# A change to a kernel

A Trainium2 kernel in Tile. Each change is traced through the code before it is run; then its result is given, and at the end why.

## The inputs

From the reference program:

~~~python
D_MODEL = 1024
BATCH = 1
SEQ = 1024
DEPTH = 1
D_FF = 2816
SSM_WIDTH = 512
SSM_GROUP = 16
SSM_GROUPS = SSM_WIDTH // SSM_GROUP
SSM_STATE = 64
DT_MIN = 1e-3
DT_MAX = 1e-1
ATT_HEADS = 8
ATT_HEAD_DIM = 64
ATT_WIDTH = ATT_HEADS * ATT_HEAD_DIM
GRID_W = 64
WIN_H = 8
WIN_W = 16
IN_COLS = SSM_WIDTH + 3 * ATT_WIDTH + 2 * D_MODEL
SPLITS = (SSM_WIDTH,
          SSM_WIDTH + ATT_WIDTH,
          SSM_WIDTH + 2 * ATT_WIDTH,
          SSM_WIDTH + 3 * ATT_WIDTH,
          SSM_WIDTH + 3 * ATT_WIDTH + D_MODEL)
EPS = 1e-6
NEG_INF = -1e30
kernel_name = "hybrid_s5_natten_macaron_encoder"
~~~

The reference program's inputs, by name, type and shape:

~~~text
x: float32 [1, 1024, 1024]
ffn1_norm: float32 [1, 1024]
ffn1_w_gate: float32 [1, 1024, 2816]
ffn1_w_up: float32 [1, 1024, 2816]
ffn1_w_down: float32 [1, 2816, 1024]
mix_norm: float32 [1, 1024]
w_in: float32 [1, 1024, 4096]
ssm_a_re_fwd: float32 [1, 32, 64]
ssm_a_im_fwd: float32 [1, 32, 64]
ssm_log_dt_fwd: float32 [1, 32]
ssm_b_re_fwd: float32 [1, 32, 64, 16]
ssm_b_im_fwd: float32 [1, 32, 64, 16]
ssm_c_re_fwd: float32 [1, 32, 16, 64]
ssm_c_im_fwd: float32 [1, 32, 16, 64]
ssm_a_re_bwd: float32 [1, 32, 64]
ssm_a_im_bwd: float32 [1, 32, 64]
ssm_log_dt_bwd: float32 [1, 32]
ssm_b_re_bwd: float32 [1, 32, 64, 16]
ssm_b_im_bwd: float32 [1, 32, 64, 16]
ssm_c_re_bwd: float32 [1, 32, 16, 64]
ssm_c_im_bwd: float32 [1, 32, 16, 64]
ssm_d: float32 [1, 512]
ssm_w_glu: float32 [1, 512, 512]
ssm_b_glu: float32 [1, 512]
att_rpb: float32 [1, 8, 15, 31]
w_branch_ssm: float32 [1, 512, 1024]
w_branch_att: float32 [1, 512, 1024]
w_out: float32 [1, 1024, 1024]
ffn2_norm: float32 [1, 1024]
ffn2_w_gate: float32 [1, 1024, 2816]
ffn2_w_up: float32 [1, 1024, 2816]
ffn2_w_down: float32 [1, 2816, 1024]
final_norm: float32 [1024]
~~~

## The kernel

This version passes the check below. Parts that the changes do not touch are left out, as marked.

~~~python
import itertools
import math
import concourse.bass as bass
import concourse.tile as tile
from concourse import mybir
F32 = mybir.dt.float32
F32R = mybir.dt.float32r
I32 = mybir.dt.int32
AF = mybir.ActivationFunctionType
ALU = mybir.AluOpType
PSUM = bass.MemoryType.PSUM
DRAM = bass.MemoryType.DRAM
P = 128
KD = 8
NT = 1024
HALF = 512
NF = 22
BLOCKS = [2, 2, 3, 3, 3, 3, 3, 3]
EPS = 1e-6
BIG = 1e30
G1, GM, G2, GF, DS, BG = 0, 8, 16, 24, 32, 36
NVEC = 40
WHOLE = slice(0, HALF)
NG = 32
NB = 16
RL = 240
PACE = 6
PHASE = 0
FILL = (36, 6, 6)
RATE = (0, 2, 4, 4, 4, 2)
FETCH = 17
GLU = 22
LATE = 29
GELU = (12, 8)
LEAD = (40,110)
def hs(half):
    return slice(half * HALF, half * HALF + HALF)
class Weights:
    def __init__(self, nc, pool):
        self.nc, self.pool = nc, pool
        self.units, self.loaded, self.split, self.at = [], 0, 0, 0
        self.raw, self.parts = {}, {}
    def plan(self, src):
        self.units.append(src)
    def load(self, upto):
        while self.loaded < min(upto, len(self.units)):
            src = self.units[self.loaded]
            n = src.shape[1]
            raw = self.pool.tile([P, 1024], F32, tag="wr", name="wr", bufs=3)
            if len(src.shape) == 3:
                n *= src.shape[2]
                self.nc.sync.dma_start(out=raw[:, :n].rearrange("p (d c) -> p d c", d=src.shape[1]), in_=src)
            else:
                self.nc.sync.dma_start(out=raw[:, :n], in_=src)
            self.raw[self.loaded] = (raw, n)
            self.loaded += 1
    def _split(self, upto):
        nc = self.nc
        while self.split < min(upto, len(self.units)):
            self.load(self.split + 1)
            raw, n = self.raw.pop(self.split)
            hi = self.pool.tile([P, 1024], F32R, tag="wh", name="wh", bufs=4)
            lo = self.pool.tile([P, 1024], F32R, tag="wl", name="wl", bufs=4)
            cuts = [0, P, n] if self.split < 2 else [0, n]
            for a, b in zip(cuts, cuts[1:]):
                nc.scalar.copy(hi[:, a:b], raw[:, a:b])
                nc.vector.tensor_tensor(
                    out=lo[:, a:b], in0=raw[:, a:b], in1=hi[:, a:b].bitcast(F32), op=ALU.subtract
                )
            self.parts[self.split] = (hi, lo)
            self.split += 1
            self.load(self.split + 3)
    def next(self, ahead=2):
        self._split(self.at + 1 + ahead)
        got = self.parts.pop(self.at)
        self.at += 1
        return got
class Body:
    def __init__(self, nc, tc, a, out, dbg=None):
        self.nc, self.tc, self.a, self.out, self.dbg = nc, tc, a, out, dbg or {}
    def mm(self, out, lhsT, rhs, start=True, stop=True):
        self.nc.tensor.matmul(out, lhsT, rhs, start=start, stop=stop)
    def bank(self, name="ps"):
        return self.psum.tile([P, HALF], F32, tag="ps", name=name, bufs=8)
    def pair(self, dt, name, pool=None, tag="b"):
        pool = pool or self.big
        return [pool.tile([P, HALF], dt, tag=tag, name=f"{name}{i}") for i in (0, 1)]
    def square_add(self, st, h, eng=None):
        nc, n = self.nc, h.shape[1]
        if "acc" not in st:
            st["acc"] = self.const.tile([P, HALF], F32, tag="acc", name="acc", bufs=2)
            nc.scalar.activation(out=st["acc"][:, :n], in_=h, func=AF.Square)
        else:
            sq = self.const.tile([P, HALF], F32, tag="sq", name="sq", bufs=2)
            nc.scalar.activation(out=sq[:, :n], in_=h, func=AF.Square)
            acc = st["acc"][:, :n]
            (eng or nc.gpsimd).tensor_tensor(out=acc, in0=acc, in1=sq[:, :n], op=ALU.add)
    def rsqrt(self, y, ps, t, m):
        nc = self.nc
        nc.scalar.activation(out=t, in_=ps, func=AF.Sqrt, bias=self.eps[:, 0:1])
        nc.vector.tensor_scalar(out=m, in0=ps, scalar1=EPS, scalar2=None, op0=ALU.add)
        nc.vector.reciprocal(y, t)
        nc.vector.tensor_tensor(out=t, in0=y, in1=y, op=ALU.mult)
        nc.vector.scalar_tensor_tensor(out=t, in0=t, scalar=-0.5, in1=m, op0=ALU.mult, op1=ALU.mult)
        nc.vector.scalar_tensor_tensor(out=y, in0=t, scalar=1.5, in1=y, op0=ALU.add, op1=ALU.mult)
    def rstd(self, st, half, then=None, n=HALF, keep=True):
        nc = self.nc
        ps, m = self.bank(), n // P
        for t in range(m):
            self.mm(ps[:, 2 * t : 2 * t + 2], st["acc"][:, t * P : t * P + P], self.ones[:, 0:2])
        new = lambda x: self.const.tile([P, 8], F32, tag=x, name=x, bufs=2)
        y = self.rt[half] = new("rt")
        self.rsqrt(y[:, : 2 * m], ps[:, : 2 * m], new("rtt")[:, : 2 * m], new("rtm")[:, : 2 * m])
        diag = self.const.tile([P, HALF], F32, tag="sq", name="diag", bufs=2)
        for t in range(m):
            nc.vector.tensor_scalar(
                out=diag[:, t * P : t * P + P], in0=self.ident, scalar1=y[:, 2 * t : 2 * t + 1], scalar2=float(NT),
                op0=ALU.mult, op1=ALU.mult,
            )
        def spread():
            ps = self.bank()
            self.mm(ps[:, :n], self.ones, diag[:, :n])
            if keep:
                self.rs[half] = self.const.tile([P, HALF], F32, tag="rs", name="rs", bufs=2)
                nc.scalar.copy(self.rs[half][:, :n], ps[:, :n])
            if then:
                then(self.rs[half] if keep else ps)
        self.defer(1, spread)
    def enter(self, h, k, half, gcol, u, pool, tag):
        nc = self.nc
        n = 16 if tag == "act" else None
        hi = pool.tile([P, HALF], F32R, tag=tag, name="uh", bufs=n)
        lo = pool.tile([P, HALF], F32R, tag=tag, name="ul", bufs=n)
        g = self.vecs[:, gcol + k : gcol + k + 1]
        nc.scalar.activation(out=hi, in_=h[k][half], func=AF.Copy, scale=g)
        nc.vector.scalar_tensor_tensor(
            out=lo, in0=h[k][half], scalar=g, in1=hi.bitcast(F32), op0=ALU.mult, op1=ALU.subtract
        )
        u[0][k][half], u[1][k][half] = hi, lo
    def new_u(self):
        return [[None, None] for _ in range(KD)], [[None, None] for _ in range(KD)]
    def defer(self, n, fn):
        self.later.append([n, fn])
    def poke(self):
        for item in list(self.later):
            item[0] -= 1
            if item[0] <= 0:
                self.later.remove(item)
                item[1]()
    def split(self, hi, lo, x):
        self.nc.scalar.copy(hi, x)
        self.nc.vector.tensor_tensor(out=lo, in0=x, in1=hi.bitcast(F32), op=ALU.subtract)
    def normed(self, h, gcol, u, place):
        sts = [{}, {}]
        def parts(d, half):
            self.enter(h, d, half, gcol, u, *place[half])
        def done(d, half):
            if half == 0 and d:
                parts(d - 1, 0)
            self.square_add(sts[half], h[d][half])
            if d == KD - 1:
                if half == 0:
                    parts(d, 0)
                else:
                    for k in range(KD):
                        parts(k, 1)
                self.defer(2, lambda: self.rstd(sts[half], half))
        done.sts = sts
        return done
    def passes(self, banks, w, cols, xh, xl, ks, halves=(0, 1), first=True, last=True):
        wh, wl = w
        n = len(ks)
        for part, xs in ((wh, (xh, xl)), (wl, (xh,))):
            for i, k in enumerate(ks):
                for j, x in enumerate(xs):
                    for half in halves:
                        st = first and part is wh and i == 0 and j == 0
                        sp = last and part is wl and i == n - 1
                        self.mm(banks[half], part[:, cols(i)], x[k][half], st, sp)
                        yield
    def run(self, gen):
        for _ in gen:
            pass
    def plan_ffn(self, W, wg, wu, wd):
        f0, pend = 0, []
        for n in BLOCKS:
            for i in range(n):
                W.plan(wg[f0 + i])
                W.plan(wu[f0 + i])
                if i == (f0 == BLOCKS[0]):
                    for src in pend:
                        W.plan(src)
            cols = slice(f0 * 256, (f0 + n) * 256)
            pend = [wd[d][:, cols] for d in range(4)] if n > 1 else [wd[:, :, cols].rearrange("d p c -> p d c")]
            f0 += n
        for src in pend:
            W.plan(src)
    def ffn(self, h, uh, ul, done, side, spans, fresh=False):
        nc, W = self.nc, self.W
        tile_f = {}
        col = lambda i: slice(i * P, i * P + P)
        def evac(f, gate, up, half):
            sg = self.tmp.tile([P, HALF], F32, tag="t1", name="sg", bufs=2)
            a = self.tmp.tile([P, HALF], F32, tag="t2", name="a", bufs=2)
            nc.vector.tensor_tensor(out=sg, in0=gate, in1=self.rs[half], op=ALU.mult)
            nc.scalar.activation(out=sg, in_=sg, func=AF.Silu)
            nc.vector.tensor_tensor(out=a, in0=up, in1=self.rs[half], op=ALU.mult)
            nc.vector.tensor_tensor(out=a, in0=a, in1=sg, op=ALU.mult)
            self.split(tile_f[f][0][half], tile_f[f][1][half], a)
        held, ended = [], []
        def settle():
            while held:
                evac(*held.pop(0))
        def gate_up(f):
            tile_f[f] = (self.pair(F32R, "ah"), self.pair(F32R, "al"))
            wg = W.next()
            wu = W.next() if f == 0 and fresh else None
            for halves in ((0,), (1,)) if f < 1 + fresh else ((0, 1),):
                g = {half: self.bank() for half in halves}
                u = None
                if wu and halves == (0,):
                    u = {0: self.bank()}
                    for k in range(KD):
                        for banks, w in ((g, wg), (u, wu)):
                            self.run(self.passes(banks, w, lambda i: col(k), uh, ul, [k], halves, k == 0, k == KD - 1))
                else:
                    self.run(self.passes(g, wg, col, uh, ul, range(KD), halves))
                self.poke()
                if f == 1 and halves == (1,):
                    settle()
                wu = wu or W.next()
                if not u:
                    u = {half: self.bank() for half in halves}
                    self.run(self.passes(u, wu, col, uh, ul, range(KD), halves))
                self.poke()
                held.extend((f, g[half], u[half], half) for half in halves)
            if f == 0 and not fresh:
                while self.later:
                    self.poke()
            if f or not fresh:
                settle()
            side()
        def last_down(f0, n):
            units = []
            for at, (half, sl) in enumerate(spans):
                xh, xl = ([{half: tile_f[f0 + i][j][half][:, sl]} for i in range(n)] for j in (0, 1))
                for dp in range(4):
                    if at == 0:
                        units.append(W.next(min(2, 3 - dp)))
                    while ended:
                        done(*ended.pop(0))
                    parts = (range(n - 1), range(n - 1, n)) if at == dp == 0 else (range(n),)
                    banks = [self.bank()[:, : sl.stop - sl.start] for _ in (0, 1)]
# ... lines 254 to 257 left out
                    for d in (0, 1):
# ... lines 259 to 261 left out
                        ended.append((2 * dp + d, half, sl))
                    if at == len(spans) - 1:
                        W._split(W.at + dp + 1)
                    self.poke()
                    side()
            while ended:
                done(*ended.pop(0))
        def down(f0, n):
            xh = [tile_f[f0 + i][0] for i in range(n)]
            xl = [tile_f[f0 + i][1] for i in range(n)]
            for dp in range(4):
                w = W.next() if n > 1 or dp == 0 else w
                o = 0 if n > 1 else dp * 256
                for d in (0, 1):
# ... lines 276 to 286 left out
        for n in BLOCKS:
            for i in range(n):
                gate_up(f0 + i)
                if i == (f0 == BLOCKS[0]) and prev:
                    down(*prev)
            prev = (f0, n)
            f0 += n
        last_down(*prev)
    def ssm_params(self, pool, keep):
        nc = self.nc
        raw = pool.tile([P, 3, NG], F32, name="sraw")
        nc.sync.dma_start(out=raw, in_=self.a["ssm_p"])
        are, aim, ldt = raw[:, 0, :], raw[:, 1, :], raw[:, 2, :]
        count = [0]
        def new():
            count[0] += 1
            return pool.tile([P, NG], F32, tag="sp", name=f"sp{count[0]}", bufs=14)
        def tt(x, y, op, out=None):
            out = new() if out is None else out
            nc.vector.tensor_tensor(out=out, in0=x, in1=y, op=op)
            return out
        def ts(x, s1, op0, s2=None, op1=None, out=None):
            out = new() if out is None else out
            if op1 is None:
                nc.vector.tensor_scalar(out=out, in0=x, scalar1=s1, scalar2=None, op0=op0)
            else:
                nc.vector.tensor_scalar(out=out, in0=x, scalar1=s1, scalar2=s2, op0=op0, op1=op1)
            return out
        def stt(x, s, y, op0, op1, out=None):
            out = new() if out is None else out
            nc.vector.scalar_tensor_tensor(out=out, in0=x, scalar=s, in1=y, op0=op0, op1=op1)
            return out
        MAGIC = 12582912.0
        def nearest(x, scale):
            n = ts(x, scale, ALU.mult, MAGIC, ALU.add)
            return ts(n, MAGIC, ALU.subtract, out=n)
        def exp(x):
# ... lines 324 to 335 left out
            e = pool.tile([P, NG], I32, tag="se", name="se", bufs=1)
# ... lines 337 to 378 left out
        L = pool.tile([P, 2, 9, NG], F32, name="lpow")
        def cmul(o, x, y, n):
            t = pool.tile([P, 4, NG], F32, tag="sc", name="sc", bufs=2)
            u = pool.tile([P, 4, NG], F32, tag="sc", name="sc", bufs=2)
            t, u = t[:, :n], u[:, :n]
            tt(x[0], y[0], ALU.mult, out=t)
            tt(x[1], y[1], ALU.mult, out=u)
            tt(t, u, ALU.subtract, out=o[0])
            tt(x[0], y[1], ALU.mult, out=t)
            tt(x[1], y[0], ALU.mult, out=u)
            tt(t, u, ALU.add, out=o[1])
        def lam(k, n=1):
            return (L[:, 0, k : k + n, :], L[:, 1, k : k + n, :])
        def wide(k, n):
            return tuple(x.to_broadcast([P, n, NG]) for x in lam(k))
# ... lines 394 to 406 left out
        self.f = keep.tile([P, 2, NG], F32, name="sf")
# ... lines 408 to 410 left out
        tt(ni, are, ALU.mult, out=u)
# ... lines 412 to 415 left out
        self.rho = keep.tile([P, NG], F32, name="rho")
# ... lines 417 to 419 left out
        self.rot = keep.tile([P, 7, 2, NG], F32, name="rot")
# ... lines 421 to 427 left out
        self.PW = keep.tile([P, 2, 8, NG], F32, name="pw")
        self.PO = keep.tile([P, 2, 8, NG], F32, name="po")
# ... lines 430 to 435 left out
    def ssm_k0(self, q):
        nc, pool = self.nc, self.ssm
        gs = slice(8 * q, 8 * q + 8)
        bc = pool.tile([P, 8, 64], F32, name="k0bc", bufs=1)
        nc.sync.dma_start(out=bc, in_=self.a["ssm_bc"][:, gs, :])
        yield
        bb = pool.tile([P, 4, P], F32, name="k0bb", bufs=1)
        t = pool.tile([P, P], F32, tag="lt", name="k0t", bufs=1)
# ... lines 444 to 450 left out
        ps = self.bank()[:, :P]
        self.mm(ps, bb[:, 0], bb[:, 2], True, False)
        self.mm(ps, bb[:, 1], bb[:, 3], False, True)
        o = pool.tile([P, P], F32, name="k0o", bufs=1)
# ... lines 455 to 461 left out
    def bbar(self, ore, oim, bc, gs, t, eng):
        n = bc.shape[1]
        fr = self.f[:, 0, gs].unsqueeze(2).to_broadcast([P, n, 16])
        fi = self.f[:, 1, gs].unsqueeze(2).to_broadcast([P, n, 16])
        br, bi = bc[:, :, 0:16], bc[:, :, 16:32]
        m = lambda o, x, y, op: eng.tensor_tensor(out=o, in0=x, in1=y, op=op)
        m(ore, br, fr, ALU.mult)
        m(t, bi, fi, ALU.mult)
        m(ore, ore, t, ALU.subtract)
        m(oim, bi, fr, ALU.mult)
        m(t, br, fi, ALU.mult)
        m(oim, oim, t, ALU.add)
    def load_bc(self, b):
        self.bc = self.ssm.tile([P, 2, 64], F32, tag="bc", name="bc", bufs=2)
        self.nc.sync.dma_start(out=self.bc, in_=self.a["ssm_bc"][:, 2 * b : 2 * b + 2, :])
    def ssm_prep(self, b):
        nc, pool, st = self.nc, self.ssm, {}
# ... lines 479 to 482 left out
        pad = pool.tile([P, 2, 2, 2, 16], F32, tag="pad", name="pad", bufs=1)
        bb = pool.tile([P, 2, 2, 16], F32, tag="bb", name="bb", bufs=1)
        t = pool.tile([P, 2, 16], F32, tag="bt", name="bt", bufs=1)
# ... lines 486 to 491 left out
        nci = pool.tile([P, 2, 16], F32, tag="nci", name="nci", bufs=1)
# ... lines 493 to 496 left out
        le = pool.tile([P, 2, 2, 8, 16], F32, tag="le", name="le", bufs=1)
        lo = pool.tile([P, 2, 2, 8, 16], F32, tag="lo", name="lo", bufs=4)
# ... lines 499 to 503 left out
        ):
            t = pool.tile([P, 2, 8, 16], F32, tag=tag, name=tag, bufs=1)
# ... lines 506 to 511 left out
        st.update(pad=pad, le=le, lo=lo)
        self.ss[b] = st
    def ssm_table(self, b):
        nc, pool, st = self.nc, self.ssm, self.ss[b]
        m = lambda o, x, y, op: nc.vector.tensor_tensor(out=o, in0=x, in1=y, op=op)
        if b % 2 == 0:
            tab = self.tab = pool.tile([P, 2, 4, P], F32, tag="tab", name="tab", bufs=1)
# ... lines 519 to 521 left out
            for i in range(7):
# ... lines 523 to 525 left out
                y = pool.tile([P, 2, 4, 64], F32, tag="tb", name="ty", bufs=1)[:, :, :, 0:n]
# ... lines 527 to 532 left out
    def ssm_operands(self, b):
        nc, pool, st = self.nc, self.ssm, self.ss[b]
        ps = self.bank()
# ... lines 536 to 539 left out
        let = pool.tile([P, 2, 2, P], F32, tag="let", name="let", bufs=2)
        nc.scalar.copy(let.rearrange("p a b c -> p (a b c)"), ps)
        st["let"] = let
        ps = self.bank()[0:32, 0 : 2 * P]
# ... lines 544 to 552 left out
        o = pool.tile([32, 2, P], F32, tag="ko", name="ko", bufs=1)
# ... lines 554 to 557 left out
    def ssm_loads(self, b):
        nc, pool, st = self.nc, self.ssm, self.ss[b]
        st["m"] = pool.tile([P, 2, P], F32, tag="mm", name="sm", bufs=3)
        st["u"] = pool.tile([P, 2, P], F32, tag="su", name="su", bufs=3)
        nc.sync.dma_start(out=st["u"], in_=self.zs[b])
        for g in (0, 1):
            src = bass.AP(
                tensor=self.rows.tensor, offset=self.rows.offset + (2 * b + g) * 16 * RL, ap=[[16, 8], [RL, 16], [1, P]]
            )
            nc.sync.dma_start(out=st["m"][:, g], in_=src)
    def ssm_enter(self, b):
        nc, pool, st = self.nc, self.ssm, self.ss[b]
        ps = self.bank().rearrange("p (c g j) -> p c g j", c=2, g=2)
        for c in (0, 1):
            for g in (0, 1):
                self.mm(ps[:, c, g], st["let"][:, c, g], st["u"][:, g])
        e = pool.tile([P, 2, 2, P], F32, tag="ev", name="ev", bufs=1)
        nc.scalar.copy(e[0:64], ps[0:64])
        nc.scalar.copy(e[64:128].rearrange("p c g j -> p (c g) j"), ps[64:128].rearrange("p c g j -> p (c g) j")[:, :, ::-1])
        st["e"] = e
    def rotate(self, x, st):
        nc, pool = self.nc, self.ssm
        tab, gs = st["tab"]
        c = tab[:, 0, gs, :].rearrange("p g j -> p (g j)")
        s = tab[:, 1, gs, :].rearrange("p g j -> p (g j)")
        ta = pool.tile([P, 2, 2 * P], F32, tag="ta", name="ta", bufs=1)
        tb = pool.tile([P, 2, 2 * P], F32, tag="tb", name="tb", bufs=1)
        xx = x.rearrange("p c g j -> p c (g j)")
        nc.vector.tensor_tensor(out=ta, in0=xx, in1=c.unsqueeze(1).to_broadcast([P, 2, 2 * P]), op=ALU.mult)
        nc.vector.tensor_tensor(out=tb, in0=xx, in1=s.unsqueeze(1).to_broadcast([P, 2, 2 * P]), op=ALU.mult)
        return ta, tb
    def ssm_scan(self, b):
        nc, pool, st = self.nc, self.ssm, self.ss[b]
        ta, tb = self.rotate(st["e"], st)
        yield
        w = pool.tile([P, 2, 2, P], F32, tag="ev", name="ww", bufs=1)
# ... lines 594 to 614 left out
    def ssm_leave(self, b):
        nc, pool, st = self.nc, self.ssm, self.ss.pop(b)
        ps = self.bank()[:, 0 : 2 * P]
        for g in (0, 1):
# ... lines 619 to 622 left out
        y = pool.tile([P, 2, P], F32, tag="sy", name="sy", bufs=1)
# ... lines 624 to 627 left out
    def ssm_steps(self):
        self.sx = self.ssm.tile([P, 2, 2, P], F32, name="sx", bufs=1)
# ... lines 630 to 633 left out
        for n in range(NB + 4):
# ... lines 635 to 648 left out
            if 0 <= n - 1 < NB:
                self.ssm_operands(n - 1)
            if n == 1 or (n % 4 == 0 and 0 < n < NB):
                next(k0[n // 4])
            yield
            if n < NB:
                self.ssm_prep(n)
            if n % 4 == 2 and n // 4 < 3:
                next(k0[n // 4 + 1])
            if n == 0 or (n % 4 == 3 and n // 4 < 3):
                next(k0[(n + 1) // 4])
            yield
# ... lines 661 to 676 left out
        for i in range(8):
            W.plan(a["w_br"][i])
        for i in range(16):
            W.plan(a["w_out"][i % 8])
    def ssm_inputs(self, u, pool, side):
        nc, W = self.nc, self.W
        col = lambda i: slice(i * P, i * P + P)
        view = lambda x: x.rearrange("p (c s r) -> p c s r", c=4, s=8)
        waiting = []
        def leave(c, banks):
            z = pool.tile([P, NT], F32, tag="z", name="z", bufs=2)
            zv = z.rearrange("p (s r c) -> p c s r", s=8, r=16)
            for half in (0, 1):
                src, rs = view(banks[half]), view(self.rs[half])
                nc.vector.tensor_tensor(
                    out=zv[:, 4 * half : 4 * half + 4], in0=src[:, :, ::-1], in1=rs[:, :, ::-1], op=ALU.mult
                )
            for b in range(4):
                for g in (0, 1):
                    o = 32 * b + 16 * g
                    nc.sync.dma_start(
                        out=self.zs[4 * c + b].rearrange("(s c) g j -> g c s j", s=8)[g],
                        in_=z[o : o + 16].rearrange("p (s j) -> p s j", s=8),
                    )
        for c in range(4):
            w = W.next()
            banks = {}
            for halves in ((0,), (1,)) if c == 0 else ((0, 1),):
                banks.update({half: self.bank() for half in halves})
                self.run(self.passes(banks, w, col, *u, range(KD), halves))
                self.poke()
            waiting.append((c, banks))
            if c:
                while self.later:
                    self.poke()
                while waiting:
                    leave(*waiting.pop(0))
            side()
    def gates(self, u):
        nc, W = self.nc, self.W
        for c in range(16):
            w = W.next()
            banks = [self.bank(), self.bank()]
            yield from self.passes(banks, w, lambda i: slice(i * P, i * P + P), *u, range(KD))
            for half in (0, 1):
                g = self.ssm.tile([P, HALF], F32, tag="g", name="g", bufs=2)
                nc.scalar.copy(g, banks[half])
                nc.sync.dma_start(out=self.gs[c, :, hs(half)], in_=g)
    def values(self, u, V):
        nc, W = self.nc, self.W
        for half in (0, 1):
            banks = [self.bank() for _ in range(4)]
            for q in range(4):
                wh, wl = W.next()
                for part, xs in ((wh, u), (wl, u[:1])):
                    for i in (0, 1):
                        k = 2 * q + i
                        for j, x in enumerate(xs):
                            for t in range(4):
                                self.mm(
                                    banks[t], x[k][half][:, t * P : t * P + P], part[:, i * HALF : i * HALF + HALF],
                                    k == 0 and j == 0 and part is wh, k == KD - 1 and part is wl,
                                )
                                yield
            for t in range(4):
                v = self.big.tile([P, HALF], F32, tag="b", name="V")
                nc.scalar.activation(out=v, in_=banks[t], func=AF.Copy, scale=self.rt[half][:, 2 * t : 2 * t + 1])
                V.append(v)
    def heads(self, u):
        nc, W = self.nc, self.W
        box = {}
        def queries_keys(hp, own, stage):
            got = []
            for which in (0, 1):
                w = W.next()
                banks = [self.bank(), self.bank()]
                if hp == 3 and which:
                    for k in range(KD):
                        yield from self.passes(
                            banks, w, lambda i: slice(k * P, k * P + P), *u, [k], (0, 1), k == 0, k == KD - 1
                        )
                else:
                    yield from self.passes(banks, w, lambda i: slice(i * P, i * P + P), *u, range(KD))
                place = (self.big, "b", None) if own else (self.mix, "qk", 8)
                hi, lo = ([place[0].tile([P, HALF], F32R, tag=place[1], name="qk", bufs=place[2]) for _ in (0, 1)] for _ in (0, 1))
                scale = 1.0 if which else -0.125
                for half in (0, 1):
                    t = stage.tile([P, HALF], F32, tag="st", name="qt", bufs=4)
                    nc.vector.tensor_tensor(out=t, in0=banks[half], in1=self.rs[half], op=ALU.mult)
                    nc.scalar.activation(out=hi[half], in_=t, func=AF.Copy, scale=scale)
                    nc.vector.scalar_tensor_tensor(
                        out=lo[half], in0=t, scalar=scale, in1=hi[half].bitcast(F32), op0=ALU.mult, op1=ALU.subtract
                    )
                got.append((hi, lo))
            box[hp] = got
        return queries_keys, box
    def attend(self, V, queries_keys, box, y, s, at):
        nc, pool = self.nc, self.mix
        bm = self.bm
        def fill(n):
            for _ in range(n):
                if next(filler, "end") == "end" and not jobs and not loaded:
                    next(ahead, None)
        def window(c):
            return max(c - 1, 0), min(c + 1, 7)
        def scores(hp, c):
            (qh, ql), (kh, kl) = box[hp]
            lo, hi = window(c)
            ps = [self.bank(), self.bank()]
            q = slice((c % 4) * P, (c % 4) * P + P)
            for half in (0, 1):
                a, b = max(lo, 4 * half), min(hi, 4 * half + 3)
                kk = slice((a - 4 * half) * P, (b - 4 * half + 1) * P)
                for i, (x, y) in enumerate(((qh, kh), (ql, kh), (qh, kl)) if a <= b else ()):
                    for e in (0, 1):
                        r = slice(64 * e, 64 * e + 64)
                        self.mm(ps[e][:, (a - lo) * P : (b - lo + 1) * P], x[c // 4][r, q], y[half][r, kk], i == 0, i == 2)
            return ps
        def soften(h, c, ps):
            lo, hi = window(c)
            n = (hi - lo + 1) * P
            t = bm[h][0 if 0 < c < 7 else 1]
            f0 = P if c == 0 else 0
            s = pool.tile([P, 384], F32, tag="s", name="s", bufs=6)
            sm = pool.tile([P, 4], F32, tag="sm", name="sm", bufs=6)
            nc.vector.tensor_tensor_reduce(
                out=s[:, :n], in0=ps[:, :n], in1=t[:, f0 : f0 + n], scale=1.0, scalar=3.0e38,
                op0=ALU.add, op1=ALU.min, accum_out=sm[:, 0:1],
            )
            nc.scalar.activation(
                out=s[:, :n], in_=s[:, :n], func=AF.Exp, bias=sm[:, 0:1], scale=-1.0, accum_out=sm[:, 1:2]
            )
            return s, sm
        def normalise(c, got):
            s, sm = got
            lo, hi = window(c)
            n = (hi - lo + 1) * P
            nc.vector.reciprocal(sm[:, 2:3], sm[:, 1:2])
            nc.vector.tensor_scalar(out=s[:, :n], in0=s[:, :n], scalar1=sm[:, 2:3], scalar2=None, op0=ALU.mult)
            return s
        def turn(c, s):
            lo, hi = window(c)
            n = hi - lo + 1
            ps = self.bank()
            for i in range(n):
                nc.tensor.transpose(ps[:, i * P : i * P + P], s[:, i * P : i * P + P], self.ident)
            pt = pool.tile([P, 384], F32, tag="pt", name="pt", bufs=4)
            nc.scalar.copy(pt[:, : n * P], ps[:, : n * P])
            return pt
        out = {}
        def values(hp, c, pt):
            lo, hi = window(c)
            half = c // 4
            if c % 4 == 0:
                out["ps"] = self.bank()
            ps = out["ps"]
            for i in range(lo, hi + 1):
                for e in (0, 1):
                    o = ps[64 * e : 64 * e + 64, (c % 4) * P : (c % 4) * P + P]
                    d = slice((2 * hp + e) * 64, (2 * hp + e) * 64 + 64)
                    self.mm(o, V[i][:, d], pt[e][:, (i - lo) * P : (i - lo + 1) * P], i == lo, i == hi)
            if c % 4 == 3 and hp < 3:
                t = pool.tile([P, HALF], F32, tag="yh", name="yh", bufs=2)
                nc.vector.tensor_copy(t, ps)
                nc.sync.dma_start(out=self.ya[hp, :, hs(half)], in_=t)
            elif c % 4 == 3:
                hi, lo = (self.big.tile([P, HALF], F32R, tag="b", name="at") for _ in (0, 1))
                self.split(hi, lo, ps)
                at[0][3][half], at[1][3][half] = hi, lo
        items = [(hp, c) for hp in range(4) for c in range(8)]
        jobs = [(y, self.sd, i, half, 0.5) for i in range(4) for half in (0, 1)]
        jobs += [(at, self.ya, i, half, 1.0) for i in range(3) for half in (0, 1)]
        stage, loaded = {}, []
        end = len(items)
        held, ending = [], iter(())
        filler = itertools.chain(
            *(queries_keys(hp, hp % 2 == 0, pool) for hp in (1, 2, 3)), self.glu(y, held)
        )
        ahead = self.merge_ahead(at)
        fill(FILL[0])
        for n in range(end + 3):
            if n % 8 == 3 and n // 8 < 3:
                self.bias(2 * (n // 8) + 2)
                self.bias(2 * (n // 8) + 3)
            if n < end:
                hp, c = items[n]
                ps = scores(hp, c)
                stage[n] = [soften(2 * hp + e, c, ps[e]) for e in (0, 1)]
            if n == end - 1:
                ending = self.glu_end(y, held, s)
            if 0 <= n - 1 < end:
                stage[n - 1] = [normalise(items[n - 1][1], x) for x in stage[n - 1]]
            for _ in range(2 * (n >= end)):
                next(ending, None)
            fill(FILL[1] + (n >= GLU) + 2 * (n >= LATE))
            if 0 <= n - 2 < end:
                stage[n - 2] = [turn(items[n - 2][1], x) for x in stage[n - 2]]
            fill(FILL[2] + (n >= GLU) + 2 * (n >= LATE))
            if 0 <= n - 3 < end:
                values(*items[n - 3], stage.pop(n - 3))
            for _ in range(RATE[min(max(n - FETCH, 0), len(RATE) - 1)]):
                if loaded:
                    self.fetched(loaded.pop(0))
                if jobs and len(loaded) < 2 and (len(jobs) > 6 or n > GLU + 4 and len(jobs) > 2 or n >= LATE):
                    loaded.append(self.fetch(jobs.pop(0), pool))
        self.run(ahead)
        self.run(ending)
    def bias(self, h):
        nc, pool = self.nc, self.pre
        raw = pool.tile([P, 384], F32, tag="raw", name="raw", bufs=1)
        src = self.a["rpb"][h]
        nc.sync.dma_start(out=raw, in_=bass.AP(tensor=src.tensor, offset=src.offset, ap=[[1, P], [1, 384]]))
        self.bm[h] = []
        for i in (0, 1):
            if h // 2 % 2:
                t = self.const.tile([P, HALF], F32, tag=("acc", "sq")[h % 2], name="bm", bufs=2)[:, :384]
            else:
                t = pool.tile([P, 384], F32, tag="bm", name="bm", bufs=4)
            nc.gpsimd.tensor_tensor(out=t, in0=self.mask[:, i, :], in1=raw[:, ::-1], op=ALU.subtract)
            self.bm[h].append(t)
    def ssm_outputs(self, i):
        nc = self.nc
        y = self.tmp.tile([P, NT], F32, tag="y", name="y", bufs=2)
        nc.sync.dma_start(out=y, in_=self.ys[i * P : i * P + P])
        return y
    def gelu(self):
        nc = self.nc
        view = lambda x: x.rearrange("p (t r c) -> p c t r", t=4, r=16)
        ys, fs, qs = {}, {}, {}
        ys[0] = self.ssm_outputs(0)
        yield
        for n in range(9):
            i, j = n // 2, n % 2
            if n < 8:
                if j == 0:
                    if i < 3:
                        ys[i + 1] = self.ssm_outputs(i + 1)
                    fs[i] = [self.tmp.tile([P, HALF], F32, tag="yf", name="yf", bufs=4) for _ in (0, 1)]
                yj = ys[i][:, hs(j)]
                q = qs[n] = self.tmp.tile([P, HALF], F32, tag="gq", name="gq", bufs=2)
                nc.scalar.activation(out=q, in_=yj, func=AF.Square)
                nc.vector.tensor_scalar(out=q, in0=q, scalar1=0.044715, scalar2=1.0, op0=ALU.mult, op1=ALU.add)
                nc.vector.tensor_tensor(out=q, in0=q, in1=yj, op=ALU.mult)
            if n:
                i, j = (n - 1) // 2, (n - 1) % 2
                q, yj = qs.pop(n - 1), ys[i][:, hs(j)]
                nc.scalar.activation(out=q, in_=q, func=AF.Tanh, scale=math.sqrt(2.0 / math.pi))
                for half in (0, 1):
                    fv = fs[i][half].rearrange("p (c t r) -> p c t r", c=4, t=8)
                    c = slice(4 * half, 4 * half + 4)
                    nc.vector.scalar_tensor_tensor(
                        out=fv[:, :, 4 * j : 4 * j + 4], in0=view(q)[:, c], scalar=1.0, in1=view(yj)[:, c],
                        op0=ALU.add, op1=ALU.mult,
                    )
                if j:
                    for half in (0, 1):
                        nc.sync.dma_start(out=self.sd[i, :, hs(half)], in_=fs[i][half])
            yield
    def glu(self, y, held):
        nc, W = self.nc, self.W
        for d in range(4):
            w = W.next()
            banks = [self.bank(), self.bank()]
            yield from self.passes(banks, w, lambda i: slice(i * P, i * P + P), *y, range(4))
            for half in (0, 1):
                g = self.big.tile([P, HALF], F32, tag="b", name="gy")
                nc.scalar.activation(
                    out=g, in_=banks[half], func=AF.Identity, bias=self.vecs[:, BG + d : BG + d + 1]
                )
                held.append((d, half, g))
        for d, half, _ in held:
            t = self.big.tile([P, HALF], F32, tag="b", name="gt")
            hi, lo = (y[i][d][half].bitcast(F32) for i in (0, 1))
            nc.gpsimd.tensor_tensor(out=t, in0=hi, in1=lo, op=ALU.add)
            y[0][d][half] = t
    def glu_end(self, y, held, s):
        nc = self.nc
        def sigmoid(i):
            if i < len(held):
                nc.scalar.activation(out=held[i][2], in_=held[i][2], func=AF.Sigmoid)
        def times(i):
            if i < len(held):
                d, half, g = held[i]
                nc.vector.tensor_tensor(out=g, in0=g, in1=y[0][d][half], op=ALU.mult)
        sigmoid(0)
        sigmoid(1)
        times(0)
        for i, (d, half, g) in enumerate(held):
            sigmoid(i + 2)
            times(i + 1)
            hi, lo = (self.big.tile([P, HALF], F32R, tag="b", name="sp") for _ in (0, 1))
            self.split(hi, lo, g)
            s[0][d][half], s[1][d][half] = hi, lo
            yield
    def fetch(self, job, pool):
        t = pool.tile([P, HALF], F32, tag="st", name="ft", bufs=4)
        self.nc.sync.dma_start(out=t, in_=job[1][job[2], :, hs(job[3])])
        return job, t
    def fetched(self, got):
        (out, _, i, half, scale), t = got
        nc = self.nc
        hi, lo = (self.big.tile([P, HALF], F32R, tag="b", name="fp") for _ in (0, 1))
        nc.scalar.activation(out=hi, in_=t, func=AF.Copy, scale=scale)
        nc.vector.scalar_tensor_tensor(
            out=lo, in0=t, scalar=scale, in1=hi.bitcast(F32), op0=ALU.mult, op1=ALU.subtract
        )
        out[0][i][half], out[1][i][half] = hi, lo
    def merge_ahead(self, a):
        W = self.W
        ahead, ba = self.ahead = [W.next(), W.next(1)], {}
        for d in (0, 1):
            banks = [self.bank(), self.bank()]
            yield from self.passes(banks, ahead[d], lambda i: slice((4 + i) * P, (5 + i) * P), *a, range(3), (0, 1), True, False)
            for half in (0, 1):
                ba[d, half] = banks[half]
    def merge(self, s, a):
        nc, W = self.nc, self.W
        mh, ml, g, bs, ended = [], [], {}, {}, []
        def load():
            if loads:
                d, half = loads.pop(0)
                ready.append((d, half))
                for i in (0, 1):
                    t = self.tmp.tile([P, HALF], F32, tag="gl", name="gl", bufs=6) if d else self.big.tile(
                        [P, HALF], F32, tag="b", name="gl"
                    )
                    g[d, i, half] = t
                    nc.sync.dma_start(out=t, in_=self.gs[8 * i + d, :, hs(half)])
        def scaled(u):
            for i in (0, 1):
                t = g[u[0], i, u[1]]
                nc.vector.tensor_tensor(out=t, in0=t, in1=self.rs[u[1]], op=ALU.mult)
        def sigmoid(u):
            for i in (0, 1):
                t = g[u[0], i, u[1]]
                nc.scalar.activation(out=t, in_=t, func=AF.Sigmoid)
        def product(x, w, o, half, ks=range(4), ps=None):
            banks = {half: ps or self.bank()}
            col = lambda i: slice((o + ks[i]) * P, (o + ks[i]) * P + P)
            self.run(self.passes(banks, w, col, *x, ks, (half,), 0 in ks, 3 in ks))
            return banks[half]
        loads = [(d, half) for d in range(KD) for half in (0, 1)]
        ready = []
        for _ in range(5):
            load()
        for _ in range(4):
            scaled(ready[0])
            sigmoid(ready.pop(0))
        ahead, ba = self.ahead
        for d in (0, 1):
            for half in (0, 1):
                bs[d, half] = product(s, ahead[d], 0, half)
        W._split(W.at + 2)
        for d in range(KD):
            w = ahead.pop(0) if ahead else W.next()
            pool, tag, n = (self.big, "b", None) if d < 4 else (self.tmp, "act", 16)
            hi, lo = ([pool.tile([P, HALF], F32R, tag=tag, name="m", bufs=n) for _ in (0, 1)] for _ in (0, 1))
            for half in (0, 1):
                x, y = g.pop((d, 0, half)), g.pop((d, 1, half))
                ps = bs.pop((d, half)) if d < 2 else product(s, w, 0, half)
                nc.vector.tensor_tensor(out=x, in0=x, in1=ps, op=ALU.mult)
                ps = product(a, w, 4, half, (3,), ba.pop((d, half))) if d < 2 else product(a, w, 4, half)
                nc.vector.tensor_tensor(out=y, in0=y, in1=ps, op=ALU.mult)
                nc.gpsimd.tensor_tensor(out=x, in0=x, in1=y, op=ALU.add)
                while ended:
                    self.split(*ended.pop(0))
                ended.append((hi[half], lo[half], x))
                if d and ready:
                    scaled(ready[0])
                    sigmoid(ready.pop(0))
                if d and (d, half) > (1, 0):
                    load()
            mh.append(hi)
            ml.append(lo)
        self.split(*ended.pop(0))
        return mh, ml
    def project(self, m, h, done):
        nc, W = self.nc, self.W
        for half in (0, 1):
            for d in range(KD):
                w = W.next()
                ps = {half: self.bank()}
                self.run(self.passes(ps, w, lambda i: slice(i * P, i * P + P), *m, range(KD), (half,)))
                self.poke()
                nc.vector.tensor_tensor(out=h[d][half], in0=h[d][half], in1=ps[half], op=ALU.add)
                done(d, half)
    def build(self):
        nc, tc, a = self.nc, self.tc, self.a
        pool = lambda name, bufs=1, **kw: tc.tile_pool(name=name, bufs=bufs, **kw)
        with pool("const") as const, pool("w", 3) as wp, pool("big", 48) as big, pool("dram", space=DRAM) as dram, pool(
            "psum", 8, space=PSUM
        ) as psum, tc.manual_schedule():
            self.const, self.big, self.psum = const, big, psum
            self.later, self.rs, self.rt = [], {}, {}
            self.W = W = Weights(nc, wp)
            scratch = lambda name, shape: dram.tile(shape, F32, name=name)
            self.zs = scratch("zs", [NB, P, 2, P])
            self.ys = scratch("ys", [4 * P, NT])
            self.rows = scratch("rows", [NG, 16, RL])
            self.k0s = scratch("k0s", [4, P, P])
            self.gs = scratch("gs", [16, P, NT])
            self.ya = scratch("ya", [4, P, NT])
            self.sd = scratch("sd", [4, P, NT])
            self.hd = scratch("hd", [KD, P, NT])
# ... lines 1081 to 1084 left out
            self.vecs = const.tile([P, NVEC], F32, name="vecs")
# ... lines 1086 to 1092 left out
            self.ident = const.tile([P, P], F32, name="ident")
            nc.sync.dma_start(out=self.ident, in_=a["ident"])
            self.ones = const.tile([P, P], F32, name="ones")
            nc.vector.memset(self.ones, 1.0 / NT)
            self.eps = const.tile([P, 1], F32, name="eps")
# ... lines 1098 to 1100 left out
            with pool("ffn1", 2) as self.tmp:
                u = self.new_u()
                place = ((self.tmp, "act"), (big, "b"))
                for half in (0, 1):
                    for k in range(KD):
                        self.enter(h, k, half, G1, u, *place[half])
                        if half == 0 and k < 2:
                            W._split(k + 1)
                W._split(3)
# ... lines 1110 to 1115 left out
                def done1(d, half, sl):
                    mix_done(d, half)
                    nc.sync.dma_start(out=self.hd[d][:, hs(half)], in_=h[d][half])
                self.ffn(h, *u, done1, nothing, [(0, WHOLE), (1, WHOLE)], True)
            with pool("keep") as keep:
# ... lines 1121 to 1124 left out
                with pool("ssm") as self.ssm:
                    self.ss = {}
                    g = self.ssm_steps()
                    V = []
                    rest = itertools.chain(self.gates(um), self.values(um, V))
                    for n, _ in enumerate(rest):
                        if n % PACE == PHASE and not LEAD[0] < n < LEAD[1] and next(g, "end") == "end":
                            break
                    self.run(g)
            yp, s, at = (([[None, None] for _ in range(4)], [[None, None] for _ in range(4)]) for _ in (0, 1, 2))
            with pool("pre") as self.pre:
                self.bm = {}
                self.mask = self.pre.tile([P, 2, 384], F32, name="mask")
                nc.sync.dma_start(out=self.mask, in_=a["mask"])
                with pool("glu") as self.tmp:
# ... lines 1140 to 1145 left out
                    for n, _ in enumerate(rest):
                        if n > GELU[0] and n % GELU[1] == 0:
                            next(g, None)
                    self.run(g)
                with pool("mix") as self.mix:
                    self.attend(V, queries_keys, box, yp, s, at)
            with pool("ffn2", 2) as self.tmp:
# ... lines 1153 to 1160 left out
                sts = [{} for _ in spans]
                last = len(spans) - 1
                def finish(at, rs):
                    half, sl = spans[at]
                    n = sl.stop - sl.start
                    for k in range(KD):
# ... lines 1167 to 1174 left out
                        o = half * HALF
                        eng = nc.scalar if at == last and k % 2 else nc.sync
                        eng.dma_start(out=self.out[k][:, o + sl.start : o + sl.stop], in_=t)
                def done2(d, half, sl):
                    t, at = h[d][half][:, sl], spans.index((half, sl))
                    self.square_add(sts[at], t, nc.vector if at else nc.gpsimd)
                    if at < last:
                        nc.scalar.activation(out=t, in_=t, func=AF.Copy, scale=self.vecs[:, GF + d : GF + d + 1])
                    if d == KD - 1:
                        then = lambda rs: finish(at, rs)
                        self.defer(2, lambda: self.rstd(sts[at], half, then, sl.stop - sl.start, at < last))
                self.ffn(h, *u, done2, nothing, spans)
                while self.later:
                    self.poke()
def layout(inputs):
# ... lines 1190 to 1192 left out
    def tiles(w, n=P):
        k, m = w.shape
        return c(w.reshape(k // P, P, m // n, n).transpose(2, 1, 0, 3).reshape(m // n, P, k // P * n))
# ... lines 1196 to 1234 left out
def program(nc, arrays):
    a = {
        n: nc.dram_tensor(f"in_{n}", v.shape, mybir.dt.from_np(v.dtype), kind="ExternalInput").ap()
        for n, v in arrays.items()
    }
    out = nc.dram_tensor("out", (KD, P, NT), F32, kind="ExternalOutput").ap()
    with tile.TileContext(nc) as tc:
        Body(nc, tc, a, out).build()
def kernel(**inputs):
    import numpy as np
    import concourse.bacc as bacc
    from concourse.bass_utils import run_bass_kernel_spmd
    arrays = layout(inputs)
    nc = bacc.Bacc("TRN2", target_bir_lowering=False, num_devices=1)
    program(nc, arrays)
    r = run_bass_kernel_spmd(nc, [{f"in_{n}": v for n, v in arrays.items()}], core_ids=[0])
    y = np.asarray(r.results[0]["out"]).reshape(1024, 64, 16).transpose(2, 1, 0).reshape(1, 1024, 1024)
    return np.ascontiguousarray(y)
~~~

## The check

Each version is built for the chip and then run in the instruction-level simulator with its race detector on. The run must end, and the outputs must be finite and agree with the reference within bounds. A version can fail by a data race, a semaphore race, a deadlock, NaN or inf, wrong values, a read of memory that it has not written, or a refusal by the build. The simulator fills memory that was never written with NaN and refuses most reads of bytes that still belong to an earlier tile. Tile gives a tile its slot at its first write; tiles of one tag take their slots in the order in which the code first writes them, while other ready work may be reordered; a deadlock over slots is found when the kernel is built. The race detector takes semaphore waits and drains, with what follows from them, as order. Queue order serves between TensorE's matmuls and transposes, except in the row-tile case below; on another engine it does not order a compute instruction's write after an earlier compute instruction's read, whatever the distance. It also counts as data races, when nothing orders them, two engines on one PSUM bank and 32-partition quadrant, reads included; two matmuls from different row tiles of one tiling mode into one bank and quadrant; and two Pool instructions in which different Q7 cores both read or both write the same 16 partitions, the cores being counted from each operand's start partition. A wait on an engine's compute instruction covers its earlier compute instructions. Most reads of SBUF or PSUM bytes last written under another tensor's name are refused, padding included.

## Change 1, to the kernel above

~~~diff
--- before.py
+++ after.py
@@ -27,9 +27,9 @@
 PACE = 6
 PHASE = 0
 FILL = (36, 6, 6)
-RATE = (0, 2, 4, 4, 4, 2)
-FETCH = 17
-GLU = 22
+RATE = (0, 4, 4, 2)
+FETCH = 16
+GLU = 23
 LATE = 29
 GELU = (12, 8)
 LEAD = (40,110)
@@ -874,10 +874,11 @@
             fill(FILL[2] + (n >= GLU) + 2 * (n >= LATE))
             if 0 <= n - 3 < end:
                 values(*items[n - 3], stage.pop(n - 3))
+            if n > FETCH:
+                while loaded:
+                    self.fetched(loaded.pop(0))
             for _ in range(RATE[min(max(n - FETCH, 0), len(RATE) - 1)]):
-                if loaded:
-                    self.fetched(loaded.pop(0))
-                if jobs and len(loaded) < 2 and (len(jobs) > 6 or n > GLU + 4 and len(jobs) > 2 or n >= LATE):
+                if jobs and (len(jobs) > 6 or n > GLU + 4 and len(jobs) > 2 or n >= LATE):
                     loaded.append(self.fetch(jobs.pop(0), pool))
         self.run(ahead)
         self.run(ending)
~~~

### Trace

1. Hunk by hunk.
   - `RATE = (0, 4, 4, 2)` and `FETCH = 16` alter how many jobs are fetched at each `n`. This touches tag `st` (bufs=4, pool mix) and DRAM `sd`, `ya`.
   - `GLU = 23` alters the `fill` counts at `n` = 22 and the gate `n > GLU + 4`.
   - The second hunk drains all of `loaded` at once when `n > FETCH` and drops the `len(loaded) < 2` cap. It touches `st`, the `fp` tiles in big tag `b` (48 slots), and lists `y`, `at`.

2. Filler clock. A `which` of `queries_keys` costs 8·2·2 + 8·2 = 48 yields, so three head pairs cost 288. `glu` costs 4·24 = 96, ending at 384. Calls made are 36 before the loop, then 12 per `n` below 23. Trip `n` covers calls 37+12n to 48+12n. The evacuation after a `which` runs on the next call: 49, 97, 145, 193, 241, 289, one at each half of each pair as applicable. Call 241 opens `n` = 17; call 289 opens `n` = 21. `box[3]` is set at `n` = 21 and `scores` needs it at 24.

3. Fetch clock.
   - `n` = 16: rate 0.
   - `n` = 17: nothing loaded; four fetches, jobs 14 to 10.
   - `n` = 18: four `fetched`, four fetches, jobs 6.
   - `n` = 19: four `fetched`; `len(jobs) > 6` is false, so no fetch.
   - `n` = 20 to 27: idle.
   - `n` = 28: two fetches (6 to 4). `n` = 29: drain two, fetch two. `n` = 30: drain two, fetch two, jobs 0. `n` = 31: drain two.

   The index `min(max(n - 16, 0), 3)` stays inside the four-entry tuple.

4. Can four held `ft` tiles starve a `qt`, also tag `st`? A `qt` written while four `ft` await a later `fetched` would wait on instructions behind it on VectorE. The `qt` writes fall at call 241 (start of `n` = 17, before the first fetch) and call 289 (`n` = 21, after the drain at 19). Trips 18 to 20 run calls 253 to 288, with no evacuation. The four `ft` of `n` = 17 wait only on `qt` readers already written. The four of `n` = 18 follow `while loaded: self.fetched(...)`, which writes all their predecessors' readers first. No cycle on `st`.

5. Does the earlier burst outrun the `b` slots? `fetched` takes two per job: 8 by `n` = 18, 16 by `n` = 19. The entry code for `um` (`mix_done`) and its pool are in left-out lines. Taking the heaviest case, 32 `um` tiles, plus 8 `V` and 8 own-`qk` of pair 2, gives 48, full. The branch `if hp == 3 and which` walks `k` outermost, six calls each, from 241. It finishes k=0,1 in trip 17, k=2,3 in 18, k=4,5 in 19, k=6,7 in 20, freeing four tiles per `k`. Freed by the end of 18: 16 against 8 needed; by 19: 24 against 16. The releasing matmuls all precede the takers.

6. Later use of `b`. Live after trip 23: `V` 8, `y` 16. `gy` adds 8. `glu` runs its tail at call 385; calls stand at 312 after `n` = 22, then 14 per trip, 382 after 27, so at `n` = 28. `gt` makes 40. Then the 16 `y` tiles release, before the twelve `at` tiles at 29 to 31. The pair-3 `at` tiles come at 30 and 34. `V`+`gy`+`gt`+`at` is at most 40, and each `sp` pair is preceded by release of its `gt` and followed by release of its `gy`.

7. Are list entries filled before reading? `glu` starts at call 289 (`n` = 21) and reads `y[k][half]` for four `k`; all are set at 19. `glu_end` is built at 31, after `held` filled at 28. `merge_ahead` needs `not jobs and not loaded`, first true in the fills of `n` = 32, with `at` rows 0 to 2 set at 31. It has 54 calls for 36 yields, and `self.run(ahead)` finishes any rest. The filler has ended, so `W.next` order is kept: `glu`, then `merge_ahead`.

8. DRAM reads. `sd` was written in `gelu`, exhausted by `self.run(g)`. `ya[2]` half 1 is written by `values` at `n` = 26, and its fetch comes at 30. Tile tracks both tensors and places the waits; a DMA is safe only after its full completion count, per the Trainium skill's DMA page.

9. PSUM: the two `merge_ahead` pairs are taken at 32 and 33, when `scores` no longer takes banks; eight slots hold them with `turn` and `values`. Operands and shapes are unchanged.

10. Weighing: nothing found cyclic or unwritten. The riskiest new access is four `ft` tiles filling all of `st`; the drain at `n` = 19, before the `qt` at call 289, closes it. The unseen residency of `um` is a small remaining doubt. The forecast is a pass.

Verdict before the run: it passes the check (chance of passing: 90 in 100).

### Result

The version passed the check.

## Why change 1 passed

A near version deadlocked:

~~~text
DeadlockException: Deadlock detected!
Tile ft_9173 (needed by I-9174, InstDMACopy from kernel.py::974) is waiting for a slot of tag 'st' of pool 'mix' (bufs=4); all of that tag's slots are held by ft_9071, ft_9073, ft_9127, ft_9129.
Tile ps_9375 (needed by I-9377, InstMatmult from kernel.py::82) is waiting for a slot of tag 'ps' (without tag= or offset=, a tile's tag is its name) of pool 'psum' (bufs=8); all of that tag's slots are held by ps_9113, ps_9114, ps_9239, ps_9342, ps_9343, ps_9350, ps_9356, ps_9374.
If the tiles on a line above must be live at the same time, raise bufs= for their tag or give some of them another tag.
  line 1250, in kernel: program(nc, arrays)
[cut]
~~~

From that version to this one:

~~~diff
--- before.py
+++ after.py
@@ -28,7 +28,7 @@
 PHASE = 0
 FILL = (36, 6, 6)
-RATE = (2, 3, 3, 2)
-FETCH = 17
-GLU = 22
+RATE = (0, 4, 4, 2)
+FETCH = 16
+GLU = 23
 LATE = 29
 GELU = (12, 8)
~~~

The riskiest place is tag `st`, four slots shared by `ft` and `qt`. `fetched` runs only under `if n > FETCH`, and nothing now caps `loaded`. So every `ft` fetched up to `n` = `FETCH` stays held.

The index `min(max(n - FETCH, 0), len(RATE) - 1)` clamps to 0 for all `n` up to `FETCH`. `RATE[0] = 0` therefore keeps trips 0 to 16 free of fetches. At 17 four are fetched; at 18 `while loaded` writes their readers before four more; 19 drains those. Each batch fits, and the next `qt`, at `n` = 21, finds every reader already written.

The near version has the same drain, with `RATE = (2, 3, 3, 2)` and `FETCH = 17`. Rate 2 then applies from `n` = 0, and nothing is drained until 18. Trips 0 and 1 fetch four; trip 2 wants a fifth. The message fits: `ft_9173` waits while `ft_9071`, `ft_9073`, `ft_9127` and `ft_9129` hold the tag. The wait on `ps_9375` likely follows, since banks of `queries_keys` are emptied into `qt` tiles that need `st`.

The rule fits the message: an `ft` slot is freed only after its readers, and those stood after the writer that waited, behind `qt` writes that need the same tag. The earlier passing kernel had `RATE[0]` = 0, a cap of two, and a drain inside the loop.

On a chip. No chip run of this version is shown, and a pass in the simulator leaves that open.

The trace in hindsight. The forecast was right. Steps 3 and 4 decided it: no fetch before `n` = 17, then batches of four whose readers are written before the next batch and before the `qt` of call 289.

The recount agrees: 48 yields per `which`, calls 241 and 289 opening trips 17 and 21, jobs 14, 10, 6, 4, 2, 0, and 54 calls for 36 yields in `merge_ahead`.

Step 3 prints the rate only for `n` = 16; the clamp gives the same 0 for trips 0 to 15, which is the part the near version lost.

Step 5 rested on an assumed residency for `um`, whose entry lines are left out. The passing build settles that no slot cycle arose there; the assumed total of 48 is not confirmed.

To carry over. When a change removes a cap on prefetched tiles and drains them only past a threshold, evaluate the clamped rate table on every trip before that threshold and compare the tiles held with the tag's slots.
